# A change to a kernel

A Trainium2 kernel in Tile. Each change is traced through the code before it is run; then its result is given, and at the end why.

## The inputs

From the reference program:

~~~python
D_MODEL = 1024
BATCH = 1
SEQ = 512
DEPTH = 1
HEAD_DIM = 64
ATTN_HEADS = 8
DILATION_GROUPS = ((128, 1), (512, 4), (2048, 16))
N_GROUPS = len(DILATION_GROUPS)
ATTN_WIDTH = ATTN_HEADS * HEAD_DIM
QKV_WIDTH = N_GROUPS * ATTN_WIDTH
BLOCK = 128
ROPE_THETA = 10000.0
NEG_INF = -1e30
SSM_GROUP = 16
SSM_GROUPS = 32
SSM_WIDTH = SSM_GROUP * SSM_GROUPS
SSM_STATE = 64
DT_MIN = 1e-3
DT_MAX = 1e-1
N_BRANCH = 2
IN_WIDTH = 3 * QKV_WIDTH + SSM_WIDTH + N_BRANCH * D_MODEL
D_FF = -(-(8 * D_MODEL) // (3 * 256)) * 256
DN_ALPHA = (2.0 * DEPTH) ** 0.25
DN_BETA = (8.0 * DEPTH) ** -0.25
LN_EPS = 1e-5
kernel_name = "dilated_attn_s5_gated_hybrid_deepnorm"
~~~

The reference program's inputs, by name, type and shape:

~~~text
x: float32 [1, 512, 1024]
w_in: float32 [1, 1024, 7168]
b_gate: float32 [1, 2, 1024]
w_attn_br: float32 [1, 512, 1024]
w_ssm_br: float32 [1, 512, 1024]
w_out: float32 [1, 1024, 1024]
ssm_a_re: float32 [1, 32, 64]
ssm_a_im: float32 [1, 32, 64]
ssm_log_dt: float32 [1, 32]
ssm_b_re: float32 [1, 32, 64, 16]
ssm_b_im: float32 [1, 32, 64, 16]
ssm_c_re: float32 [1, 32, 16, 64]
ssm_c_im: float32 [1, 32, 16, 64]
ssm_d: float32 [1, 512]
w_glu: float32 [1, 512, 1024]
ln1_g: float32 [1, 1024]
ln1_b: float32 [1, 1024]
w_ff_gate: float32 [1, 1024, 2816]
w_ff_up: float32 [1, 1024, 2816]
w_ff_down: float32 [1, 2816, 1024]
ln2_g: float32 [1, 1024]
ln2_b: float32 [1, 1024]
~~~

## The kernel

This version passes the check below. Parts that the changes do not touch are left out, as marked.

~~~python
import math
from contextlib import ExitStack
import numpy as np
import concourse.bass as bass
import concourse.tile as tile
from concourse import mybir
F32 = mybir.dt.float32
F32R = mybir.dt.float32r
I32 = mybir.dt.int32
AF = mybir.ActivationFunctionType
ALU = mybir.AluOpType
P = 128
S = 512
D = 1024
KT = D // P
NTT = S // P
DFF = 2816
NFF = DFF // P
NH = 8
NPAIR = 4
NG = 32
NGP = 16
ALPHA = 2.0 ** 0.25
EPS = 1e-5
RND = 12582912.0
NEG = -1e30
AHEAD = 100
NLAST = 4
UNIT_U = 0
UNIT_QKV = 2
UNIT_GATE = 20
N_IN_UNITS = 28
def emit(ctx, tc, i, out, probe=None):
    nc = tc.nc
    pe, dve, act, pool, sp = nc.tensor, nc.vector, nc.scalar, nc.gpsimd, nc.sync
    cp = ctx.enter_context(tc.tile_pool(name="cp", bufs=1))
    wp = ctx.enter_context(tc.tile_pool(name="wp", bufs=2))
    ap_ = ctx.enter_context(tc.tile_pool(name="ap_", bufs=4))
    ps = ctx.enter_context(tc.tile_pool(name="ps", bufs=8, space=bass.MemoryType.PSUM))
    dr = ctx.enter_context(tc.tile_pool(name="dr", bufs=1, space=bass.MemoryType.DRAM))
    def bank(name):
        return ps.tile([P, 512], F32, tag="bank", name=name)
    def split(hi, lo, src, scale=None):
        if scale is None:
            act.copy(hi, src)
            dve.tensor_tensor(lo, src, hi.bitcast(F32), op=ALU.subtract)
        else:
            act.mul(hi, src, scale)
            dve.scalar_tensor_tensor(lo, src, scale, hi.bitcast(F32), op0=ALU.mult, op1=ALU.subtract)
    def weights(src, shape, name, slot=None):
        raw = wp.tile([P, 2048], F32, tag="wraw", name=f"{name}_raw")
        sp.dma_start(raw, src)
        k, c = shape
        res = []
        for u in range(2):
            if slot is None:
                hi = wp.tile([P, 1024], F32R, tag="whi", name=f"{name}_hi{u}", bufs=3)
                lo = wp.tile([P, 1024], F32R, tag="wlo", name=f"{name}_lo{u}", bufs=3)
            else:
                hl = slot(f"{name}_{u}", F32R)
                hi, lo = hl[:, 0:1024], hl[:, 1024:2048]
            with tc.high_priority(AHEAD):
                split(hi, lo, raw[:, 1024 * u : 1024 * (u + 1)])
            res.append((hi.rearrange("p (k c) -> p k c", k=k), lo.rearrange("p (k c) -> p k c", k=k)))
        return res
    def mm3(dst, a, b, first, last):
        pe.matmul(dst, a[0], b[0], start=first, stop=False)
        pe.matmul(dst, a[0], b[1], start=False, stop=False)
        pe.matmul(dst, a[1], b[0], start=False, stop=last)
    def act_pair(name):
        hi = [ap_.tile([P, 4, 512], F32R, tag="act", name=f"{name}_hi{j}") for j in range(2)]
        lo = [ap_.tile([P, 4, 512], F32R, tag="act", name=f"{name}_lo{j}") for j in range(2)]
        return hi, lo
    def kslice(pair, k, cols=slice(None)):
        return pair[0][k // 4][:, k % 4, cols], pair[1][k // 4][:, k % 4, cols]
    pa_ctx = ExitStack()
    pa = pa_ctx.enter_context(tc.tile_pool(name="pa", bufs=1))
    at = pa_ctx.enter_context(tc.tile_pool(name="at", bufs=2))
    def big(name, dt=F32):
        return pa.tile([P, 2048], dt, tag="big", name=name, bufs=9)
    def gat(name, dt=F32):
        return pa.tile([P, 2048], dt, tag="gat", name=name, bufs=4)
    warm = at.tile([P, 512], F32, tag="tv", name="warm")
    pool.memset(warm, 0.0)
    wb_ = bank("warm_b")
    for _ in range(5):
        pe.matmul(wb_, warm[:, 0:P], warm, start=True, stop=True)
    ident = cp.tile([P, P], F32, name="ident")
    xr = [wp.tile([P, 2048], F32, tag="wraw", name=f"x_raw{j}") for j in range(2)]
    xp = act_pair("x")
    small = pa.tile([P, 3, NGP], F32, name="small")
    act.dma_start(small, i["ssm_small"])
    wu0_raw = big("wu0_raw")
    for q in range(4):
        cs = slice(1024 * (q % 2), 1024 * (q % 2) + 1024)
        sp.dma_start(xr[q // 2][:, cs], i["xT"][:, 1024 * q : 1024 * q + 1024])
        if q < 2:
            act.dma_start(wu0_raw[:, cs], i["w_in"][UNIT_U][:, cs])
    wu0 = []
    for q in range(4):
        for e in range(2):
            k = 2 * q + e
            split(xp[0][k // 4][:, k % 4, :], xp[1][k // 4][:, k % 4, :], xr[q // 2][:, 512 * (k % 4) : 512 * (k % 4) + 512])
        if q < 2:
            hi = wp.tile([P, 1024], F32R, tag="whi", name=f"wu0_hi{q}", bufs=3)
            lo = wp.tile([P, 1024], F32R, tag="wlo", name=f"wu0_lo{q}", bufs=3)
            split(hi, lo, wu0_raw[:, 1024 * q : 1024 * (q + 1)])
            wu0.append(tuple(z.rearrange("p (k c) -> p k c", k=8) for z in (hi, lo)))
    rope = pa.tile([P, 2, 512], F32, name="rope")
    masks = pa.tile([P, 2, 256], F32, name="masks")
    bgate = pa.tile([P, 16], F32, name="bgate")
    prep = gat("prep")
    sm = prep[:, 0:1024].rearrange("p (a r e) -> p a r e", a=2, r=2)
    zt = prep[:, 1024:2048]
    dmat = pa.tile([P, 8, 16], F32, name="dmat")
    sp.dma_start(sm, i["ssm_bc"])
    sp.dma_start(dmat, i["dmat"])
    sp.dma_start(bgate, i["bgate"])
    sp.dma_start(ident, i["ident"])
    sp.dma_start(rope, i["rope"])
    sp.dma_start(masks, i["masks"])
    dve.tensor_scalar(bgate, bgate, 0.5, None, op0=ALU.mult)
    t16s = pa.tile([P, 12, NGP], F32, name="t16s")
    n16 = iter(range(12))
    def t16():
        return t16s[:, next(n16), :]
    def ts(o, a, s1, op0, s2=None, op1=None):
        if s2 is None:
            dve.tensor_scalar(o, a, s1, None, op0=op0)
        else:
            dve.tensor_scalar(o, a, s1, s2, op0=op0, op1=op1)
    def stt(o, a, s1, b, op0, op1):
        dve.scalar_tensor_tensor(o, a, s1, b, op0=op0, op1=op1)
    def tt(o, a, b, op):
        dve.tensor_tensor(o, a, b, op=op)
    def nearest(o, a, scale):
        ts(o, a, scale, ALU.mult)
        ts(o, o, RND, ALU.add)
        ts(o, o, RND, ALU.subtract)
    w0, w1, w2, w3, w4, w5 = (t16() for _ in range(6))
    wi = t16().bitcast(I32)
    def exp16(o, a):
        ts(w0, a, -160.0, ALU.max, 140.0, ALU.min)
# ... lines 144 to 190 left out
    are, aim, ldt = (small[:, j, :] for j in range(3))
    dtt, er, cr, ci, den = (t16() for _ in range(5))
    pw = pa.tile([P, 2, NGP, 9], F32, name="pw")
    pwr = pa.tile([P, 2, NGP, 8], F32, name="pwr")
    a8 = pa.tile([P, 2, NGP, 8], F32, name="a8")
# ... lines 196 to 219 left out
    tt(ci, ci, den, ALU.mult)
    def cmul(eng, dst_r, dst_i, ar, ai, br, bi, tmp, negi=False):
        eng.tensor_tensor(dst_r, ar, br, op=ALU.mult)
        eng.tensor_tensor(tmp, ai, bi, op=ALU.mult)
        eng.tensor_tensor(dst_r, dst_r, tmp, op=ALU.subtract)
        eng.tensor_tensor(dst_i, ar, bi, op=ALU.mult)
        eng.tensor_tensor(tmp, ai, br, op=ALU.mult)
        eng.tensor_tensor(dst_i, dst_i, tmp, op=ALU.add)
    def bc(a, n):
        return a.unsqueeze(2).broadcast_to([P, NGP, n])
    ptmp = pa.tile([P, NGP, 4], F32, name="ptmp")
    def powers(t, n0, base):
        s = slice(n0 + 1, 2 * n0 + 1)
        lim = min(t.shape[3], 2 * n0 + 1)
        s = slice(n0 + 1, lim)
        m = lim - n0 - 1
        cmul(dve, t[:, 0, :, s], t[:, 1, :, s], t[:, 0, :, 1 : m + 1], t[:, 1, :, 1 : m + 1],
             bc(t[:, 0, :, n0], m), bc(t[:, 1, :, n0], m), ptmp[:, :, :m])
    for n0 in (1, 2, 4):
        powers(pw, n0, None)
    dve.tensor_copy(a8[:, :, :, 1], pw[:, :, :, 8])
    for n0 in (1, 2, 4):
        powers(a8, n0, None)
    for j in range(8):
        dve.tensor_copy(pwr[:, :, :, j], pw[:, :, :, 8 - j])
    a64 = pa.tile([P, 2, NGP], F32, name="a64")
    cmul(dve, a64[:, 0], a64[:, 1], a8[:, 0, :, 7], a8[:, 1, :, 7], a8[:, 0, :, 1], a8[:, 1, :, 1], ptmp[:, :, 0])
    bb = pa.tile([P, 2, NGP, 16], F32, name="bb")
    btmp = zt[:, 0:256].rearrange("p (g h) -> p g h", g=NGP)
    b_raw = sm[:, 0].rearrange("p r (g h) -> p r g h", h=16)
    c_raw = sm[:, 1].rearrange("p r (g h) -> p r g h", h=16)
    cmul(pool, bb[:, 0], bb[:, 1], bc(cr, 16), bc(ci, 16), b_raw[:, 0], b_raw[:, 1], btmp)
    pwn = pa.tile([P, NGP, 8], F32, name="pwn")
    ts(pwn, pw[:, 1, :, 0:8], -1.0, ALU.mult)
    def outer(eng, dst, a, b, bn, gh, neg):
        nq = 1 if eng is pool else 2
        for q in range(nq):
            n = 8 // nq
            gs = slice(8 * gh + n * q, 8 * gh + n * (q + 1))
            ds = slice(n * q, n * (q + 1))
            sh = [P, n, 8, 16]
            if nq == 1:
                z = zt
            else:
                z = at.tile([P, 512], F32, tag="tv", name=f"z{gh}{q}{int(neg)}")
            z = z.rearrange("p (g j h) -> p g j h", g=n, j=8)
            ar, ai = (a[:, r, gs].unsqueeze(2).broadcast_to(sh) for r in range(2))
            br, bi = (b[:, r, gs, 0:8].unsqueeze(3).broadcast_to(sh) for r in range(2))
            dre, dim = dst[:, ds, 0], dst[:, ds, 1]
            eng.tensor_tensor(dre, ar, br, op=ALU.mult)
            eng.tensor_tensor(z, ai, bi, op=ALU.mult)
            eng.tensor_tensor(dre, dre, z, op=ALU.subtract)
            if neg:
                bm = bn[:, gs, 0:8].unsqueeze(3).broadcast_to(sh)
                eng.tensor_tensor(dim, ar, bm, op=ALU.mult)
            else:
                eng.tensor_tensor(dim, ar, bi, op=ALU.mult)
            eng.tensor_tensor(z, ai, br, op=ALU.mult)
            eng.tensor_tensor(dim, dim, z, op=ALU.subtract if neg else ALU.add)
    pmT = [None, None]
    zss = [None, None]
    ca = [None, None]
    def make_zs(gh):
        zss[gh] = gat(f"zs{gh}").rearrange("p (g r j h) -> p g r j h", g=8, r=2, j=8)
        outer((pool, dve)[gh], zss[gh], bb, pwr, None, gh, False)
    def make_ca(gh):
        t = gat(f"ca{gh}").rearrange("p (g r j h) -> p g r j h", g=8, r=2, j=8)
        outer((pool, dve)[gh], t, c_raw, pw, pwn, gh, True)
        ca[gh] = t.rearrange("p g r j h -> p g r (j h)")
    def make_pm(gh):
        pmT[gh] = big(f"pmT{gh}").rearrange("p (g r m) -> p g r m", g=8, r=2)
        zf = zss[gh].rearrange("p g r j h -> p (g r) (j h)")
        pf = pmT[gh].rearrange("p g r m -> p (g r m)")
        for q in range(4):
            b = bank(f"pt{gh}{q}")
            for e in range(4):
                pe.transpose(b[:, 128 * e : 128 * e + 128], zf[:, 4 * q + e, :], ident)
            act.copy(pf[:, 512 * q : 512 * (q + 1)], b)
    kdr = dr.tile([NG, 16, 240], F32, name="kdr")
    tm = [None, None]
    def make_k():
        zer = pa.tile([16, 1, 112], F32, name="zer")
        pool.memset(zer, 0.0)
        sp.dma_start(kdr.rearrange("g h e -> h g e")[:, :, 0:112], zer.broadcast_to([16, NG, 112]))
        ksb = big("ksb")[:, 0:1024].rearrange("p (a e) -> p a e", a=8)
        for q2 in range(2):
            b = bank(f"kb{q2}")
            for gq in range(4 * q2, 4 * q2 + 4):
                for q in range(4):
                    g = 4 * gq + q
                    gp, par = g // 2, g % 2
                    rows = slice(64 * par, 64 * par + 64)
                    for r in range(2):
                        pe.matmul(b[32 * q : 32 * q + 16, 128 * (gq % 4) : 128 * (gq % 4) + 128],
                                  bb[rows, r, gp, :], ca[gp // 8][rows, gp % 8, r, :],
                                  start=(r == 0), stop=(r == 1), tile_position=(64 * par, 32 * q))
            for q in range(4):
                rows = slice(32 * q, 32 * q + 16)
                act.copy(ksb[rows, 4 * q2 : 4 * q2 + 4, :], b[rows].rearrange("p (g e) -> p g e", g=4))
        for q in range(4):
            rows = slice(32 * q, 32 * q + 16)
            dve.tensor_tensor(ksb[rows, :, 0:16], ksb[rows, :, 0:16], dmat[rows], op=ALU.add)
            sp.dma_start(kdr.rearrange("(a q) h e -> q h a e", q=4)[q][:, :, 112:240], ksb[rows])
        for j in range(2):
            tm[j] = big(f"tm{j}").rearrange("p (g m) -> p g m", g=16)
        for j in range(8):
            for h in range(2):
                sp.dma_start(tm[h][16 * j : 16 * j + 16],
                             kdr.rearrange("g h e -> h g e")[:, 16 * h : 16 * h + 16, 16 * (7 - j) : 16 * (7 - j) + 128])
    def proj_unit(idx, name):
        return weights(i["w_in"][idx], (8, 128), name)
    def proj_tile(w, c, name):
        b = bank(name)
        for k in range(KT):
            mm3(b, (w[c][0][:, k, :], w[c][1][:, k, :]), kslice(xp, k), k == 0, k == KT - 1)
        return b
    udr = dr.tile([512, 512], F32, name="udr")
    ydr = dr.tile([512, 512], F32, name="ydr")
    ssm = {}
    def u_tile(w, un, c):
        if un == 0:
            if c == 1:
                return
            ssm["usb"] = big("usb").rearrange("p (q t) -> p q t", q=4)
            bs = [bank(f"pu0{e}") for e in range(2)]
            for kh in range(2):
                for e in range(2):
                    for k in range(4 * kh, 4 * kh + 4):
                        mm3(bs[e], (wu0[e][0][:, k, :], wu0[e][1][:, k, :]), kslice(xp, k), k == 0, k == KT - 1)
            for e in range(2):
                act.copy(ssm["usb"][:, e, :].rearrange("p (j c) -> p c j", j=8),
                         bs[e].rearrange("p (c j) -> p c j", j=8))
            return
        usb = ssm["usb"]
        b = proj_tile(w, c, f"pu{un}{c}")
        act.copy(usb[:, 2 * un + c, :].rearrange("p (j c) -> p c j", j=8),
                 b.rearrange("p (c j) -> p c j", j=8))
        if un == 1 and c == 1:
            sp.dma_start(udr.rearrange("(q p) t -> p q t", p=P), usb)
            ssm["ut"] = big("ut").rearrange("p (g c) -> p g c", g=NG)
            for j in range(8):
                sp.dma_start(ssm["ut"][16 * j : 16 * j + 16],
                             udr.rearrange("(g h) (j c) -> j h g c", h=16, j=8)[j])
    def state_inputs():
        ut = ssm["ut"]
        sst = big("sst").rearrange("p (r g c) -> p r g c", r=2, g=NGP)
        for r in range(2):
            for hf in range(2):
                b = bank(f"sb{r}{hf}")
                for gp in range(8 * hf, 8 * hf + 8):
                    for par in range(2):
                        pe.matmul(b[64 * par : 64 * par + 64, 64 * (gp % 8) : 64 * (gp % 8) + 64],
                                  pmT[hf][:, gp % 8, r, 64 * par : 64 * par + 64], ut[:, 2 * gp + par, :],
                                  start=True, stop=True)
                act.copy(sst[:, r, 8 * hf : 8 * hf + 8, :], b.rearrange("p (g c) -> p g c", g=8))
        sv = sst.rearrange("p r g (b s) -> p r g b s", s=8)
        c1, c2 = (zt[:, 256 * j : 256 * (j + 1)].rearrange("p (r g b) -> p r g b", r=2, g=NGP) for j in range(2))
        sh3 = [P, NGP, 8]
        m_r, m_i = (a8[:, r, :, 1].unsqueeze(2).broadcast_to(sh3) for r in range(2))
        for s in range(1, 8):
            lr, li = sv[:, 0, :, :, s - 1], sv[:, 1, :, :, s - 1]
            nr, ni = sv[:, 0, :, :, s], sv[:, 1, :, :, s]
            pool.tensor_tensor(c1[:, 0], lr, m_r, op=ALU.mult)
            pool.tensor_tensor(c1[:, 1], li, m_r, op=ALU.mult)
            pool.tensor_tensor(c2[:, 0], li, m_i, op=ALU.mult)
            pool.tensor_tensor(c2[:, 1], lr, m_i, op=ALU.mult)
            pool.tensor_tensor(nr, nr, c1[:, 0], op=ALU.add)
            pool.tensor_tensor(nr, nr, c2[:, 0], op=ALU.subtract)
            pool.tensor_tensor(ni, ni, c1[:, 1], op=ALU.add)
            pool.tensor_tensor(ni, ni, c2[:, 1], op=ALU.add)
        gx = pwr.rearrange("p r g j -> p r (g j)").rearrange("p r (b g) -> p r b g", g=NGP)
        pool.memset(gx[:, :, 0, :], 0.0)
        pool.tensor_copy(gx[:, :, 1, :], sv[:, :, :, 0, 7])
        e1 = pa.tile([P, 2, NGP], F32, name="e1")
        for b in range(1, 7):
            cmul(pool, gx[:, 0, b + 1], gx[:, 1, b + 1], gx[:, 0, b], gx[:, 1, b], a64[:, 0], a64[:, 1], e1[:, 0])
            pool.tensor_tensor(gx[:, :, b + 1, :], gx[:, :, b + 1, :], sv[:, :, :, b, 7], op=ALU.add)
        hst = gat("hst").rearrange("p (r g b s) -> p r g b s", r=2, g=NGP, b=8)
        hsh = [P, NGP, 8, 8]
        gr, gi = (gx[:, r].rearrange("p b g -> p g b").unsqueeze(3).broadcast_to(hsh) for r in range(2))
        qr, qi = (a8[:, r].unsqueeze(2).broadcast_to(hsh) for r in range(2))
        cmul(pool, hst[:, 0], hst[:, 1], gr, gi, qr, qi, zt.rearrange("p (g b s) -> p g b s", g=NGP, b=8))
        for r in range(2):
            pool.tensor_tensor(hst[:, r, :, :, 1:8], hst[:, r, :, :, 1:8], sv[:, r, :, :, 0:7], op=ALU.add)
        hf_ = hst.rearrange("p r g b s -> p r g (b s)")
        ssm["hf"] = hst.rearrange("p r g b s -> p r g (b s)")
    def ssm_out(q):
        if q == 0:
            ssm["ysb"] = big("ysb").rearrange("p (g c) -> p g c", g=NG)
        ysb, ut, hf_ = ssm["ysb"], ssm["ut"], ssm["hf"]
        b = bank(f"yb{q}")
        half, par = q // 2, q % 2
        rows = slice(64 * par, 64 * par + 64)
        for gl in range(8):
            g = 2 * (8 * half + gl) + par
            pe.matmul(b[:, 64 * gl : 64 * gl + 64], tm[g // 16][:, g % 16, :], ut[:, g, :],
                      start=(gl == 0), stop=False)
        for gl in range(8):
            gp = 8 * half + gl
            for r in range(2):
                pe.matmul(b[:, 64 * gl : 64 * gl + 64], ca[half][rows, gl, r, :], hf_[rows, r, gp, :],
                          start=False, stop=(r == 1 and gl == 7))
        y2 = at.tile([P, 512], F32, tag="sw", name=f"y2_{q}")
        act.square(y2, b)
        ts(y2, y2, 0.044715, ALU.mult, 1.0, ALU.add)
        tt(y2, y2, b, ALU.mult)
        act.activation(y2, y2, AF.Tanh, scale=math.sqrt(2.0 / math.pi))
        stt(ysb.rearrange("p (f g a) c -> p f a g c", f=2, a=2)[:, half, par],
            y2.rearrange("p (g c) -> p g c", g=8), 1.0, b.rearrange("p (g c) -> p g c", g=8), ALU.add, ALU.mult)
        if q == 3:
            yv = ydr.rearrange("(g h) (i c) -> i h g c", h=16, i=8)
            for j in range(8):
                sp.dma_start(yv[j], ysb[16 * j : 16 * j + 16])
            ssm["ych"] = big("ych")
            sp.dma_start(ssm["ych"].rearrange("p (q t) -> p q t", q=4), ydr.rearrange("(q p) t -> p q t", p=P))
    st = [pa.tile([P, 2, 4, NH], F32, name=f"st{j}") for j in range(2)]
    oa = [big(f"oa{j}").rearrange("p (q t) -> p q t", q=4) for j in range(2)]
    def qk_tile(dv, w, c, g, hp, name):
        b = proj_tile(w, c, f"p{name}{hp}")
        sw = at.tile([P, 512], F32, tag="sw", name=f"sw{name}{hp}")
        cq = at.tile([P, 512], F32, tag="cq", name=f"cq{name}{hp}")
        dve.stream_shuffle(sw, b, list(range(16, 32)) + list(range(16)))
        tt(cq, b, rope[:, 0, :], ALU.mult)
        (dve if g < 2 else pool).tensor_tensor(sw, sw, rope[:, 1, :], op=ALU.mult)
        if g == 0:
            tt(dv[:, hp, :], cq, sw, ALU.add)
        else:
            tt(dv[:, hp, :].rearrange("p (r n) -> p n r", r=4), cq.rearrange("p (n r) -> p n r", r=4),
               sw.rearrange("p (n r) -> p n r", r=4), ALU.add)
    def v_tile(dv, w, un, tt2, g, name):
        b = bank(f"p{name}{un}{tt2}")
        for th in range(2):
            tb = 2 * tt2 + th
            for k in range(KT):
                xh, xl = kslice(xp, k)
                if g == 0:
                    xh, xl = (z[:, 128 * tb : 128 * tb + 128] for z in (xh, xl))
                else:
                    xh, xl = (z.rearrange("p (n r) -> p r n", r=4)[:, tb, :] for z in (xh, xl))
                mm3(b[:, 256 * th : 256 * th + 256], (xh, xl),
                    (w[k // 4][0][:, k % 4, :], w[k // 4][1][:, k % 4, :]), k == 0, k == KT - 1)
        act.copy(dv[:, 2 * tt2 : 2 * tt2 + 2, 256 * un : 256 * un + 256], b.rearrange("p (b c) -> p b c", b=2))
    units = {}
    def attn_keys(kind, blk):
        if kind == 0:
            return [(qkv[0], kb) for kb in range(max(blk - 1, 0), blk + 1)]
        return [(qkv[1], blk), (qkv[2], blk)]
    def attn_scores(kind, h, b2):
        hp, hh = h // 2, h % 2
        rows = slice(64 * hh, 64 * hh + 64)
        sb = bank(f"s{kind}{h}{b2}")
        pts = []
# ... lines 472 to 489 left out
        for blk, ks, n, so, mk in pts:
            sx = at.tile([P, 256], F32, tag="sx", name=f"sx{kind}{h}{blk}")
            pt = at.tile([P, 256], F32, tag="pt", name=f"pt{kind}{h}{blk}")
# ... lines 493 to 497 left out
    def attn_turn(kind, h, b2):
# ... lines 499 to 504 left out
        tv = at.tile([P, 512], F32, tag="tv", name=f"tv{kind}{h}{b2}")
# ... lines 506 to 510 left out
        units[kind, h, b2] = pts, tv
    def attn_values(kind, h, b2):
        hp, hh = h // 2, h % 2
        pts, tv = units.pop((kind, h, b2))
# ... lines 515 to 526 left out
    def merge_stats():
        sel = at.tile([8, NPAIR, P], F32, tag="sw", name="sel")
# ... lines 529 to 531 left out
        for kind in range(2):
# ... lines 533 to 541 left out
        mg = at.tile([8, 512], F32, tag="sw", name="mg")
        zg = at.tile([8, 512], F32, tag="cq", name="zg")
        tt(mg, sts[0][0], sts[1][0], ALU.min)
        for kind in range(2):
# ... lines 546 to 550 left out
        selr = at.tile([8, NPAIR, P], F32R, tag="tv", name="selr")
# ... lines 552 to 554 left out
        for kind in range(2):
            tt(sts[kind][0], sts[kind][0], zg, ALU.mult)
            split(whl[kind][0], whl[kind][1], sts[kind][0])
        merged.update(sel=selr, w=whl)
        for n in ("h", "l"):
            merged[n] = big(f"at{n}", F32R).rearrange("p (q t) -> p q t", q=4)
    def merge_pair(hp):
        wb = [bank(f"wb{hp}{k}") for k in range(2)]
        for kind in range(2):
            for e in range(2):
                pe.matmul(wb[kind], merged["sel"][:, hp, :], merged["w"][kind][e], start=(e == 0), stop=(e == 1))
        tt(oa[0][:, hp, :], oa[0][:, hp, :], wb[0], ALU.mult)
        a1 = at.tile([P, 512], F32, tag="cq", name=f"a1{hp}")
        tt(a1.rearrange("p (n r) -> p n r", r=4), oa[1][:, hp, :].rearrange("p (r n) -> p n r", r=4),
           wb[1].rearrange("p (n r) -> p n r", r=4), ALU.mult)
        tt(a1, a1, oa[0][:, hp, :], ALU.add)
        split(merged["h"][:, hp, :], merged["l"][:, hp, :], a1)
    gts = [None] * 4
    def gate_tile(w, un, c):
        ch = 2 * un + c
        if ch % 4 == 0:
            gts[ch // 4] = gat(f"gt{ch // 4}").rearrange("p (q t) -> p q t", q=4)
        b = proj_tile(w, c, f"pg{ch}")
        act.activation(gts[ch // 4][:, ch % 4, :], b, AF.Tanh, bias=bgate[:, ch : ch + 1], scale=0.5)
    qkv = [None] * 3
    fill = {}
    def at_step(n, fn, *a):
        fill.setdefault(n, []).append((fn, a))
    steps = []
    for un in range(2):
        for c in range(2):
            steps.append(("u", un, c))
    for g in range(3):
        for which in ("k", "q", "v"):
            for un in range(2):
                for c in range(2):
                    steps.append((which, g, un, c))
    for un in range(8):
        for c in range(2):
            steps.append(("g", un, c))
    at_step(0, make_zs, 0)
    at_step(0, make_zs, 1)
    at_step(0, make_ca, 0)
    at_step(0, make_ca, 1)
    at_step(6, make_pm, 0)
    at_step(8, make_pm, 1)
    at_step(10, state_inputs)
    at_step(13, make_k)
    for q in range(4):
        at_step(21 + 2 * q, ssm_out, q)
    def weave(kind, order, first, num=1, den=1):
        n = len(order)
        for j in range(n + 2):
            sidx = first + j * num // den
            if 0 <= j - 2:
                at_step(sidx, attn_values, kind, *order[j - 2])
            if 0 <= j - 1 < n:
                at_step(sidx, attn_turn, kind, *order[j - 1])
            if j < n:
                at_step(sidx, attn_scores, kind, *order[j])
    order = [(2 * hp + hh, b2) for hp in range(NPAIR) for b2 in range(2) for hh in range(2)]
    weave(0, order, 17)
    weave(1, order, 39, 3, 4)
    gluin = {}
    def split_y():
        yh, yl = (big(f"y{n}", F32R) for n in ("h", "l"))
        split(yh, yl, ssm["ych"], 0.5)
        gluin["y"] = [z.rearrange("p (q t) -> p q t", q=4) for z in (yh, yl)]
    at_step(52, split_y)
    at_step(53, merge_stats)
    def weights_for(sidx):
        t = steps[sidx]
        if t[0] == "u":
            return proj_unit(UNIT_U + t[1], f"wu{t[1]}")
        if t[0] == "g":
            return proj_unit(UNIT_GATE + t[1], f"wg{t[1]}")
        which, g, un, _ = t
        idx = UNIT_QKV + 6 * g + 2 * "kqv".index(which) + un
        if which == "v":
            return weights(i["w_in"][idx], (4, 256), f"wv{g}{un}")
        return proj_unit(idx, f"w{which}{g}{un}")
    for n, t in enumerate(steps):
        if n % 2 == 0 and n > 0:
            w = weights_for(n)
        if t[0] == "u":
            u_tile(w if n > 1 else None, t[1], t[2])
        elif t[0] == "g":
            gate_tile(w, t[1], t[2])
        else:
            which, g, un, c = t
            if un == 0 and c == 0:
                dv = big(f"{which}{g}").rearrange("p (b c) -> p b c", b=4)
                if which == "k":
                    qkv[g] = [None, dv, None]
                else:
                    qkv[g][0 if which == "q" else 2] = dv
            if which == "v":
                v_tile(dv, w, un, c, g, f"v{g}")
            else:
                qk_tile(dv, w, c, g, 2 * un + c, f"{which}{g}")
        for fn, a in fill.get(n, ()):
            fn(*a)
    for n in sorted(m for m in fill if m >= len(steps)):
        for fn, a in fill[n]:
            fn(*a)
    gh_, gl_ = (big(f"g{n}", F32R).rearrange("p (q t) -> p q t", q=4) for n in ("h", "l"))
    for un in range(2):
        w = weights(i["w_glu"][un], (4, 256), f"wl{un}")
        for c in range(2):
            bs = []
            for e in range(2):
                b = bank(f"gl{un}{c}{e}")
                for k in range(4):
                    co = slice(128 * e, 128 * e + 128)
                    mm3(b, (w[c][0][:, k, co], w[c][1][:, k, co]), (gluin["y"][0][:, k, :], gluin["y"][1][:, k, :]), k == 0, k == 3)
                bs.append(b)
            th = at.tile([P, 512], F32, tag="sw", name=f"th{un}{c}")
            act.activation(th, bs[1], AF.Tanh, scale=0.5)
            stt(th, th, 1.0, bs[0], ALU.add, ALU.mult)
            split(gh_[:, 2 * un + c, :], gl_[:, 2 * un + c, :], th, 0.5)
            if un == 0:
                merge_pair(2 * c)
                merge_pair(2 * c + 1)
    mx = act_pair("mix")
    for un in range(2):
        wa = weights(i["w_abr"][un], (4, 256), f"wa{un}")
        ws = weights(i["w_sbr"][un], (4, 256), f"ws{un}")
        for c in range(4):
# ... lines 683 to 691 left out
            m2 = at.tile([P, 512], F32, tag="sw", name=f"m2{ch}")
            m1 = at.tile([P, 512], F32, tag="cq", name=f"m1{ch}")
# ... lines 694 to 700 left out
    pb = ctx.enter_context(tc.tile_pool(name="pb", bufs=1))
    bt = ctx.enter_context(tc.tile_pool(name="bt", bufs=2))
    def ffslot(name, dt=F32):
        return pb.tile([P, 2048], dt, tag="ff", name=name, bufs=11)
# ... lines 705 to 709 left out
    hn = pb.tile([P, NTT, D], F32, name="hn")
    epsb = pb.tile([P, 2], F32, name="epsb")
    pool.memset(epsb[:, 0:1], -0.5)
    def rstd(mv):
        ts(mv[:, 2:3], mv[:, 1:2], EPS, ALU.add)
        pool.tensor_tensor(mv[:, 3:4], mv[:, 2:3], epsb[:, 0:1], op=ALU.pow)
    def scaled(z, mv, g, b):
        stt(z, z, mv[:, 0:1], g, ALU.subtract, ALU.mult)
        stt(z, z, mv[:, 3:4], b, ALU.mult, ALU.add)
    bst1 = [bt.tile([P, 2, 6], F32, name=f"bsta{t}", bufs=1) for t in range(NTT)]
    hp_ = tuple([ffslot(f"h{n}{j}", F32R).rearrange("p (k t) -> p k t", k=4) for j in range(2)] for n in "hl")
    def wo_part(w, un, t):
        b = bank(f"wo{un}{t}")
        d = b[:, 0:256]
        for k in range(KT):
            mm3(d, kslice(mx, k, slice(128 * t, 128 * t + 128)),
                (w[k // 4][0][:, k % 4, :], w[k // 4][1][:, k % 4, :]), k == 0, k == KT - 1)
        cs = slice(256 * un, 256 * un + 256)
        stt(hn[:, t, cs], xn[t // 2][:, t % 2, cs], ALPHA, d, ALU.mult, ALU.add)
    def norm_h(t):
        mv = bt.tile([P, 4], F32, tag="mv", name=f"mva{t}")
        dve.bn_stats(bst1[t][:, 1, :], hn[:, t, 512:1024])
        dve.bn_aggr(mv[:, 0:2], bst1[t])
        rstd(mv)
        for j in range(2):
            cs = slice(512 * j, 512 * j + 512)
            scaled(hn[:, t, cs], mv, lnb[:, 0, cs], lnb[:, 1, cs])
    def turn_h(t):
        z = hn[:, t, :]
        tsl = slice(128 * t, 128 * t + 128)
        for j in range(2):
            b = bank(f"hb{t}{j}")
            for e in range(4):
                k = 4 * j + e
                pe.transpose(b[:, 128 * e : 128 * e + 128], z[:, 128 * k : 128 * k + 128], ident)
            split(hp_[0][j][:, :, tsl], hp_[1][j][:, :, tsl], b.rearrange("p (e c) -> p e c", e=4))
    for un in range(2):
# ... lines 747 to 753 left out
        for un in (2, 3):
# ... lines 755 to 761 left out
    def ff_weights(src, kk, name):
        raw = wp.tile([P, 2048], F32, tag="wraw", name=f"{name}_raw")
        sp.dma_start(raw, src)
        res = []
        for u in range(2):
            pl, nb = ((wp, 3), (pb, 2))[turn[0] % 5 >= 3]
            turn[0] += 1
            hi = pl.tile([P, 1024], F32R, tag="whi", name=f"{name}_hi{u}", bufs=nb)
            lo = pl.tile([P, 1024], F32R, tag="wlo", name=f"{name}_lo{u}", bufs=nb)
# ... lines 771 to 774 left out
    def ff_mm(f, e, cs):
        if (f, e) not in fb:
            fb[f, e] = bank(f"fg{f}{e}")
        for k in range(KT):
            mm3(fb[f, e][:, cs], (fw[f][e][0][:, k, :], fw[f][e][1][:, k, :]), kslice(hp_, k, cs), k == 0, k == KT - 1)
    def ff_gate(f):
        if f % 2 == 0:
# ... lines 782 to 784 left out
            else:
                slot = ap_.tile([P, 4, 512], F32R, tag="act", name=f"ff{f // 2}")
                ffs.append(slot.rearrange("p (e c) t -> p e c t", e=2))
        cur = ffs[-1]
        th = bt.tile([P, 512], F32, tag="fth", name=f"fth{f}")
        act.activation(th, fb[f, 0], AF.Tanh, scale=0.5)
# ... lines 791 to 793 left out
    first = [(0, 0), (0, 1), (1, 0), (1, 1)]
# ... lines 795 to 814 left out
    def down(w, k, t, e):
        f, c = k // 2, k % 2
        mm3(acc[t][e], (ffs[f][:, 0, c, 128 * t : 128 * t + 128], ffs[f][:, 1, c, 128 * t : 128 * t + 128]),
            (w[0][:, 0, 512 * e : 512 * e + 512], w[1][:, 0, 512 * e : 512 * e + 512]), k == 0, k == NFF - 1)
# ... lines 819 to 826 left out
    for t in range(NTT):
        z = hn[:, t, :]
        bst = bt.tile([P, 2, 6], F32, tag="bst", name=f"bstb{t}")
        mv = bt.tile([P, 4], F32, tag="mv", name=f"mvb{t}")
# ... lines 831 to 838 left out
        if t < NTT - 1:
            nm = bt.tile([P, 1], F32, tag="nm", name=f"nm{t}")
# ... lines 841 to 852 left out
    half = 32
# ... lines 854 to 863 left out
    prev, cur = j >= q, j <= q
# ... lines 865 to 868 left out
    for hp in range(NPAIR):
# ... lines 870 to 883 left out
    def units(m, nk, cols):
        k, c = m.shape
        t = m.reshape(k // (nk * P), nk, P, c // cols, cols).transpose(0, 3, 2, 1, 4)
        return np.ascontiguousarray(t.reshape(-1, P, nk * cols))
    def pairs(m, nk, cols):
        k, c = m.shape
        t = m.reshape(nk, P, c // (2 * cols), 2, cols).transpose(2, 1, 3, 0, 4)
        return t.reshape(-1, P, 2 * nk * cols)
# ... lines 892 to 894 left out
    def state(m):
        return m.reshape(NGP, 2, 64, *m.shape[2:]).transpose(1, 2, 0, *range(3, m.ndim + 1)).reshape(P, NGP, *m.shape[2:])
    are, aim = state(a["ssm_a_re"][0]), state(a["ssm_a_im"][0])
# ... lines 898 to 914 left out
def build(inputs, probe=None):
    import concourse.bacc as bacc
    a = {k: np.asarray(v) for k, v in inputs.items()}
    arrays = {f"in_{k}": np.ascontiguousarray(v) for k, v in {**layout(a), **constants()}.items()}
    nc = bacc.Bacc("TRN2", target_bir_lowering=False, num_devices=1)
    aps = {k[3:]: nc.dram_tensor(k, v.shape, mybir.dt.from_np(v.dtype), kind="ExternalInput").ap()
           for k, v in arrays.items()}
    out = nc.dram_tensor("out_dram", (S, D), F32, kind="ExternalOutput").ap()
    with tile.TileContext(nc) as tc:
        with ExitStack() as ctx:
            with tc.manual_schedule(engines={mybir.EngineType.PE}):
                emit(ctx, tc, aps, out, probe)
    return nc, arrays
def kernel(**inputs):
    from concourse.bass_utils import run_bass_kernel_spmd
    nc, arrays = build(inputs)
    r = run_bass_kernel_spmd(nc, [arrays], core_ids=[0])
    return np.asarray(r.results[0]["out_dram"]).reshape(1, S, D)
~~~

## The check

Each version is built for the chip and then run in the instruction-level simulator with its race detector on. The run must end, and the outputs must be finite and agree with the reference within bounds. A version can fail by a data race, a semaphore race, a deadlock, NaN or inf, wrong values, a read of memory that it has not written, or a refusal by the build. The simulator fills memory that was never written with NaN and refuses most reads of bytes that still belong to an earlier tile. Tile gives a tile its slot at its first write; tiles of one tag take their slots in the order in which the code first writes them, while other ready work may be reordered; a deadlock over slots is found when the kernel is built.

## Change 1, to the kernel above

~~~diff
--- before.py
+++ after.py
@@ -26,6 +26,7 @@
 NEG = -1e30
 AHEAD = 100
 NLAST = 4
+A0, A1 = 17.0, 39.5
 UNIT_U = 0
 UNIT_QKV = 2
 UNIT_GATE = 20
@@ -83,6 +84,8 @@
     warm = at.tile([P, 512], F32, tag="tv", name="warm")
     pool.memset(warm, 0.0)
     wb_ = bank("warm_b")
+    wact = at.tile([P, 1], F32, tag="wact", name="wact", bufs=1)
+    act.activation(wact, warm[:, 0:1], AF.Exp)
     for _ in range(5):
         pe.matmul(wb_, warm[:, 0:P], warm, start=True, stop=True)
     ident = cp.tile([P, P], F32, name="ident")
@@ -100,11 +103,13 @@
     for q in range(4):
         for e in range(2):
             k = 2 * q + e
-            split(xp[0][k // 4][:, k % 4, :], xp[1][k // 4][:, k % 4, :], xr[q // 2][:, 512 * (k % 4) : 512 * (k % 4) + 512])
+            with tc.high_priority():
+                split(xp[0][k // 4][:, k % 4, :], xp[1][k // 4][:, k % 4, :], xr[q // 2][:, 512 * (k % 4) : 512 * (k % 4) + 512])
         if q < 2:
             hi = wp.tile([P, 1024], F32R, tag="whi", name=f"wu0_hi{q}", bufs=3)
             lo = wp.tile([P, 1024], F32R, tag="wlo", name=f"wu0_lo{q}", bufs=3)
-            split(hi, lo, wu0_raw[:, 1024 * q : 1024 * (q + 1)])
+            with tc.high_priority():
+                split(hi, lo, wu0_raw[:, 1024 * q : 1024 * (q + 1)])
             wu0.append(tuple(z.rearrange("p (k c) -> p k c", k=8) for z in (hi, lo)))
     rope = pa.tile([P, 2, 512], F32, name="rope")
     masks = pa.tile([P, 2, 256], F32, name="masks")
@@ -282,10 +287,18 @@
     def make_zs(gh):
         zss[gh] = gat(f"zs{gh}").rearrange("p (g r j h) -> p g r j h", g=8, r=2, j=8)
         outer((pool, dve)[gh], zss[gh], bb, pwr, None, gh, False)
+    bb2 = prep[:, 0:512].rearrange("p (a g h) -> p a g h", a=2, h=16)
+    for r in range(2):
+        for par in range(2):
+            sp.dma_start(bb2[64 * r : 64 * r + 64, par], bb[64 * par : 64 * par + 64, r])
     def make_ca(gh):
         t = gat(f"ca{gh}").rearrange("p (g r j h) -> p g r j h", g=8, r=2, j=8)
         outer((pool, dve)[gh], t, c_raw, pw, pwn, gh, True)
-        ca[gh] = t.rearrange("p g r j h -> p g r (j h)")
+        ca[gh] = gat(f"cas{gh}").rearrange("p (a g e) -> p a g e", a=2, g=8)
+        tf = t.rearrange("p g r j h -> p r g (j h)")
+        for r in range(2):
+            for par in range(2):
+                sp.dma_start(ca[gh][64 * r : 64 * r + 64, par], tf[64 * par : 64 * par + 64, r])
     def make_pm(gh):
         pmT[gh] = big(f"pmT{gh}").rearrange("p (g r m) -> p g r m", g=8, r=2)
         zf = zss[gh].rearrange("p g r j h -> p (g r) (j h)")
@@ -308,11 +321,9 @@
                 for q in range(4):
                     g = 4 * gq + q
                     gp, par = g // 2, g % 2
-                    rows = slice(64 * par, 64 * par + 64)
-                    for r in range(2):
-                        pe.matmul(b[32 * q : 32 * q + 16, 128 * (gq % 4) : 128 * (gq % 4) + 128],
-                                  bb[rows, r, gp, :], ca[gp // 8][rows, gp % 8, r, :],
-                                  start=(r == 0), stop=(r == 1), tile_position=(64 * par, 32 * q))
+                    pe.matmul(b[32 * q : 32 * q + 16, 128 * (gq % 4) : 128 * (gq % 4) + 128],
+                              bb2[:, par, gp, :], ca[gp // 8][:, par, gp % 8, :],
+                              start=True, stop=True, tile_position=(0, 32 * q))
             for q in range(4):
                 rows = slice(32 * q, 32 * q + 16)
                 act.copy(ksb[rows, 4 * q2 : 4 * q2 + 4, :], b[rows].rearrange("p (g e) -> p g e", g=4))
@@ -328,9 +339,11 @@
                              kdr.rearrange("g h e -> h g e")[:, 16 * h : 16 * h + 16, 16 * (7 - j) : 16 * (7 - j) + 128])
     def proj_unit(idx, name):
         return weights(i["w_in"][idx], (8, 128), name)
-    def proj_tile(w, c, name):
+    def proj_tile(w, c, name, mid=None):
         b = bank(name)
         for k in range(KT):
+            if k == 4 and mid:
+                mid()
             mm3(b, (w[c][0][:, k, :], w[c][1][:, k, :]), kslice(xp, k), k == 0, k == KT - 1)
         return b
     udr = dr.tile([512, 512], F32, name="udr")
@@ -401,31 +414,29 @@
         cmul(pool, hst[:, 0], hst[:, 1], gr, gi, qr, qi, zt.rearrange("p (g b s) -> p g b s", g=NGP, b=8))
         for r in range(2):
             pool.tensor_tensor(hst[:, r, :, :, 1:8], hst[:, r, :, :, 1:8], sv[:, r, :, :, 0:7], op=ALU.add)
-        hf_ = hst.rearrange("p r g b s -> p r g (b s)")
-        ssm["hf"] = hst.rearrange("p r g b s -> p r g (b s)")
+        h2 = big("h2").rearrange("p (a g c) -> p a g c", a=2, g=NGP)
+        hf = hst.rearrange("p r g b s -> p r g (b s)")
+        for r in range(2):
+            for par in range(2):
+                sp.dma_start(h2[64 * r : 64 * r + 64, par], hf[64 * par : 64 * par + 64, r])
+        ssm["h2"] = h2
     def ssm_out(q):
         if q == 0:
             ssm["ysb"] = big("ysb").rearrange("p (g c) -> p g c", g=NG)
-        ysb, ut, hf_ = ssm["ysb"], ssm["ut"], ssm["hf"]
+        ysb, ut, h2 = ssm["ysb"], ssm["ut"], ssm["h2"]
         b = bank(f"yb{q}")
-        half, par = q // 2, q % 2
-        rows = slice(64 * par, 64 * par + 64)
         for gl in range(8):
-            g = 2 * (8 * half + gl) + par
-            pe.matmul(b[:, 64 * gl : 64 * gl + 64], tm[g // 16][:, g % 16, :], ut[:, g, :],
-                      start=(gl == 0), stop=False)
-        for gl in range(8):
-            gp = 8 * half + gl
-            for r in range(2):
-                pe.matmul(b[:, 64 * gl : 64 * gl + 64], ca[half][rows, gl, r, :], hf_[rows, r, gp, :],
-                          start=False, stop=(r == 1 and gl == 7))
+            g = 8 * q + gl
+            gp, par = g // 2, g % 2
+            d = b[:, 64 * gl : 64 * gl + 64]
+            pe.matmul(d, tm[g // 16][:, g % 16, :], ut[:, g, :], start=True, stop=False)
+            pe.matmul(d, ca[gp // 8][:, par, gp % 8, :], h2[:, par, gp, :], start=False, stop=True)
         y2 = at.tile([P, 512], F32, tag="sw", name=f"y2_{q}")
         act.square(y2, b)
         ts(y2, y2, 0.044715, ALU.mult, 1.0, ALU.add)
         tt(y2, y2, b, ALU.mult)
         act.activation(y2, y2, AF.Tanh, scale=math.sqrt(2.0 / math.pi))
-        stt(ysb.rearrange("p (f g a) c -> p f a g c", f=2, a=2)[:, half, par],
-            y2.rearrange("p (g c) -> p g c", g=8), 1.0, b.rearrange("p (g c) -> p g c", g=8), ALU.add, ALU.mult)
+        stt(ysb[:, 8 * q : 8 * q + 8, :].rearrange("p g c -> p (g c)"), y2, 1.0, b, ALU.add, ALU.mult)
         if q == 3:
             yv = ydr.rearrange("(g h) (i c) -> i h g c", h=16, i=8)
             for j in range(8):
@@ -434,8 +445,8 @@
             sp.dma_start(ssm["ych"].rearrange("p (q t) -> p q t", q=4), ydr.rearrange("(q p) t -> p q t", p=P))
     st = [pa.tile([P, 2, 4, NH], F32, name=f"st{j}") for j in range(2)]
     oa = [big(f"oa{j}").rearrange("p (q t) -> p q t", q=4) for j in range(2)]
-    def qk_tile(dv, w, c, g, hp, name):
-        b = proj_tile(w, c, f"p{name}{hp}")
+    def qk_tile(dv, w, c, g, hp, name, mid):
+        b = proj_tile(w, c, f"p{name}{hp}", mid)
         sw = at.tile([P, 512], F32, tag="sw", name=f"sw{name}{hp}")
         cq = at.tile([P, 512], F32, tag="cq", name=f"cq{name}{hp}")
         dve.stream_shuffle(sw, b, list(range(16, 32)) + list(range(16)))
@@ -446,9 +457,11 @@
         else:
             tt(dv[:, hp, :].rearrange("p (r n) -> p n r", r=4), cq.rearrange("p (n r) -> p n r", r=4),
                sw.rearrange("p (n r) -> p n r", r=4), ALU.add)
-    def v_tile(dv, w, un, tt2, g, name):
+    def v_tile(dv, w, un, tt2, g, name, mid):
         b = bank(f"p{name}{un}{tt2}")
         for th in range(2):
+            if th == 1:
+                mid()
             tb = 2 * tt2 + th
             for k in range(KT):
                 xh, xl = kslice(xp, k)
@@ -570,11 +583,11 @@
         tt(a1, a1, oa[0][:, hp, :], ALU.add)
         split(merged["h"][:, hp, :], merged["l"][:, hp, :], a1)
     gts = [None] * 4
-    def gate_tile(w, un, c):
+    def gate_tile(w, un, c, mid):
         ch = 2 * un + c
         if ch % 4 == 0:
             gts[ch // 4] = gat(f"gt{ch // 4}").rearrange("p (q t) -> p q t", q=4)
-        b = proj_tile(w, c, f"pg{ch}")
+        b = proj_tile(w, c, f"pg{ch}", mid)
         act.activation(gts[ch // 4][:, ch % 4, :], b, AF.Tanh, bias=bgate[:, ch : ch + 1], scale=0.5)
     qkv = [None] * 3
     fill = {}
@@ -592,36 +605,38 @@
     for un in range(8):
         for c in range(2):
             steps.append(("g", un, c))
-    at_step(0, make_zs, 0)
-    at_step(0, make_zs, 1)
-    at_step(0, make_ca, 0)
-    at_step(0, make_ca, 1)
-    at_step(6, make_pm, 0)
-    at_step(8, make_pm, 1)
-    at_step(10, state_inputs)
-    at_step(13, make_k)
+    at_step(0.5, make_zs, 0)
+    at_step(0.5, make_zs, 1)
+    at_step(0.5, make_ca, 0)
+    at_step(0.5, make_ca, 1)
+    at_step(6.5, make_pm, 0)
+    at_step(8.5, make_pm, 1)
+    at_step(10.5, state_inputs)
+    at_step(13.5, make_k)
     for q in range(4):
-        at_step(21 + 2 * q, ssm_out, q)
-    def weave(kind, order, first, num=1, den=1):
-        n = len(order)
-        for j in range(n + 2):
-            sidx = first + j * num // den
-            if 0 <= j - 2:
-                at_step(sidx, attn_values, kind, *order[j - 2])
-            if 0 <= j - 1 < n:
-                at_step(sidx, attn_turn, kind, *order[j - 1])
-            if j < n:
-                at_step(sidx, attn_scores, kind, *order[j])
+        at_step(23 + 2 * q, ssm_out, q)
+    def weave(kind, order, first, pitch, lag):
+        for j, o in enumerate(order):
+            n = first + math.floor(2 * j * pitch) / 2
+            at_step(n + 2 * lag, attn_values, kind, *o)
+            at_step(n + lag, attn_turn, kind, *o)
+            at_step(n, attn_scores, kind, *o)
     order = [(2 * hp + hh, b2) for hp in range(NPAIR) for b2 in range(2) for hh in range(2)]
-    weave(0, order, 17)
-    weave(1, order, 39, 3, 4)
+    weave(0, order, A0, 1.0, 1.0)
+    weave(1, order, A1, 0.75, 1.0)
+    for n in fill:
+        rank = {attn_values: 0, attn_turn: 1, attn_scores: 2}
+        fill[n].sort(key=lambda z: rank.get(z[0], 3))
     gluin = {}
     def split_y():
         yh, yl = (big(f"y{n}", F32R) for n in ("h", "l"))
         split(yh, yl, ssm["ych"], 0.5)
         gluin["y"] = [z.rearrange("p (q t) -> p q t", q=4) for z in (yh, yl)]
-    at_step(52, split_y)
-    at_step(53, merge_stats)
+    at_step(52.5, split_y)
+    at_step(53.5, merge_stats)
+    def run_fill(n):
+        for fn, a in fill.pop(n, ()):
+            fn(*a)
     def weights_for(sidx):
         t = steps[sidx]
         if t[0] == "u":
@@ -636,10 +651,12 @@
     for n, t in enumerate(steps):
         if n % 2 == 0 and n > 0:
             w = weights_for(n)
+        def mid(n=n):
+            run_fill(n)
         if t[0] == "u":
             u_tile(w if n > 1 else None, t[1], t[2])
         elif t[0] == "g":
-            gate_tile(w, t[1], t[2])
+            gate_tile(w, t[1], t[2], mid)
         else:
             which, g, un, c = t
             if un == 0 and c == 0:
@@ -649,14 +666,12 @@
                 else:
                     qkv[g][0 if which == "q" else 2] = dv
             if which == "v":
-                v_tile(dv, w, un, c, g, f"v{g}")
+                v_tile(dv, w, un, c, g, f"v{g}", mid)
             else:
-                qk_tile(dv, w, c, g, 2 * un + c, f"{which}{g}")
-        for fn, a in fill.get(n, ()):
-            fn(*a)
-    for n in sorted(m for m in fill if m >= len(steps)):
-        for fn, a in fill[n]:
-            fn(*a)
+                qk_tile(dv, w, c, g, 2 * un + c, f"{which}{g}", mid)
+        run_fill(n + 0.5)
+    for n in sorted(fill):
+        run_fill(n)
     gh_, gl_ = (big(f"g{n}", F32R).rearrange("p (q t) -> p q t", q=4) for n in ("h", "l"))
     for un in range(2):
         w = weights(i["w_glu"][un], (4, 256), f"wl{un}")
~~~

### Trace

1. Hunks in order.
 - `A0, A1` constants.
 - `wact`: new [P,1] tile in `at`, one ACT Exp of `warm`.
 - Two `tc.high_priority()` wrappers on the x and wu0 splits.
 - `bb2`: a view of `prep[:, 0:512]`, filled by four sp DMAs from `bb`.
 - `make_ca`: new tile `cas{gh}` of tag `gat` (bufs=4), four sp DMAs each.
 - `make_k`: one 128-row matmul instead of two 64-row ones.
 - `proj_tile`, `qk_tile`, `v_tile`, `gate_tile`: a `mid` callback in the middle of the tile.
 - `state_inputs`: new tile `h2` of tag `big` (bufs=9, unchanged), four DMAs.
 - `ssm_out`: q now covers groups 8q to 8q+7, two matmuls per group, start per group; contiguous `ysb` write.
 - Fill positions: half steps; `ssm_out` at 23, 25, 27, 29 instead of 21, 23, 25, 27; new `weave` and `run_fill`.

2. `wact` is [P,1] and reads `warm` after the memset. `warm` keeps its `tv` slot slightly longer and is then released. The priority wrappers alter order only. Closed.

3. Does `bb2` destroy live data? `prep[:, 0:512]` is `sm[:, 0]`, that is `b_raw`. Its only printed reader is the Pool `cmul` into `bb`, and the DMAs, later in the code, overwrite what it reads, so Tile makes them wait for it. `c_raw` is columns 512 to 1023 and `zt` is 1024 to 2047. Rows: `bb2[64r.., par]` takes `bb[64par.., r]`, so a column of the contraction holds r=0 above r=1 for one parity. Four DMAs write all 128 rows and both `par`. Closed.

4. Does the `gat` ring cycle? First writes: prep, zs0, zs1, ca0 fill four slots. cas0 is fifth and waits for zs0, freed by the transposes of `make_pm(0)` at 6.5. ca1 takes the slot of zs1 or ca0 (ca0 is free once the cas0 copies end), and cas1 the next. hst takes ca1's slot after its copy. PE reaches 6.5 and 8.5 without needing cas. gt0 to gt3 come at step 40 and later, when prep, hst and both cas are dead. No cycle there.

5. `make_k` contraction: bb2 and cas have the same r-over-64 order, so the sum over 128 rows equals the former two-matmul sum. Output rows 32q to 32q+15, `tile_position=(0, 32*q)`, matches start partitions 0 and 32q. Correct.

6. `ssm_out` flags: `start=True` on each group clears the written bits of the whole bank, as the Trainium skill's PSUM page says. Here each 64-column group is finished by its second matmul before the next `start`, and only bits are cleared, not data. The sums hold. `ysb[:, 8q:8q+8]` matches g = 8q+gl. Closed.

7. The `big` ring, nine slots, is what h2 enlarges. Is there room? First writes in code order with steps: wu0_raw(0), usb(0), ut(3), k0(4), pmT0(6.5), q0(8), pmT1(8.5), sst(10.5), h2(10.5), v0(12), ksb, tm0, tm1(13.5), k1(16), q1(20), oa0(22), ysb(23), v1(24), k2(28).
 By step 20 wu0_raw, usb, pmT0, pmT1, sst and ksb have died. Alive:
 - ut, read by `ssm_out` through q=3 (step 29);
 - h2, likewise through step 29;
 - tm0, read by q=0,1 (g<16), through step 25; tm1 through step 29;
 - k0, q0, v0, read by kind-0 attention (`attn_keys` returns `qkv[0]`), scores at 17 to 32, values at 19 to 34;
 - k1, for kind 1, from 39.5 on;
 - oa0, but only from step 22 on, when the left-out part of `attn_values` first writes it; the printed `merge_pair` reads it.
 Without oa0 that is eight at step 20. q1 is the ninth and oa0, at 22, the tenth.

8. Does oa0 wait resolvably? The earliest release is tm0, after `ssm_out(1)` at step 25. PE is scheduled manually, in code order. Steps 20 and 21 drain into `sw`/`cq` (bufs=2 each) and from there into q1, which has its slot. Steps 22 and 23 drain likewise. `ssm_out(0)` at 23 keeps yb0, since ysb comes after oa0 in the ring. Step 24 and 25 keep two pv banks, whose copies go to v1, later than oa0 in the ring. yb1 is the fourth held bank. Four of the eight remain for attention, so PE may perhaps get past 25; the bank use inside `attn_turn` and `attn_values` is left out.

9. Suppose it does. tm0's slot goes to oa0. Now alive: ut, h2, tm1, k0, q0, v0, k1, oa0, q1, again nine. ysb is next. Its write is `stt(ysb[...], y2, 1.0, b, ...)`, so yb0 and y2_0 are held until a slot comes. The next releases are ut, h2 and tm1, only after `ssm_out(3)` at step 29, or k0/q0 at 32.

10. Can PE reach the matmuls of `ssm_out(3)`? Held with ysb unslotted: yb0 and yb1, with y2_0 and y2_1 filling both `sw` slots; yb2 (its y2 has no `sw` slot); four v1 banks, one for each of steps 24 to 27, whose `act.copy(dv[...])` waits for v1, behind ysb. That is 7. Step 28's k2 tile takes the eighth, and its `stream_shuffle` needs `sw`, which is full. The attention fill at 28 and the tile of step 29 need a ninth bank, and yb3 one more. None of the eight can drain without ysb or v1, and those need PE to pass 29. A cycle.

11. Is the same count fatal before the change? Without h2, alive at 22 are ut, tm0, tm1, k0, q0, v0, k1, q1, ysb: exactly nine. oa0 (22) waits only until `ssm_out(1)` at 23, which frees tm0. v1 waits from 24 to 27 with four banks held, while yb2 and yb3 drain into ysb. This fits, so the count agrees with the passing code, and h2 is the tile too many.

12. Remaining places: `mid` in `v_tile` runs at th==1, with the half-written bank untouched by the fill. At 52.5 the last kind-1 values run before `split_y`, which is appended after them. `run_fill` pops each key, and the final loop takes only leftovers. `weave(1)` starts at 39.5, after v2's last tile at 39. No fault.

13. Weighing: data layout and arithmetic hold. The one fault is capacity: h2 in `big` with bufs=9, living from 10.5 to 29, makes oa0, then ysb and v1, wait on PE work that sits behind their own undrained PSUM banks. It does not depend on engine timing, since PE order and ring order are fixed. The only unseen premise is that `attn_values` writes oa0. The forecast is a slot deadlock, likely found at build.

Verdict before the run: it deadlocks (chance of passing: 10 in 100).

### Result

The version deadlocked.

~~~text
DeadlockException: Deadlock detected!
Tile ysb_1730 (needed by I-1753, InstTensorScalarPtr from kernel.py::138) is waiting for a slot of tag 'big' of pool 'pa' (bufs=9); all of that tag's slots are held by h2_990, k0_508, k1_1329, oa0_317, q0_678, q1_1525, tm1_1192, ut_489, v0_1036.
Tile y2_2_2096 (needed by I-2097, InstActivation from kernel.py::435) is waiting for a slot of tag 'sw' of pool 'at' (bufs=2); all of that tag's slots are held by y2_0_1748, y2_1_1918.
Tile pk20_2138 (needed by I-2139, InstMatmult from kernel.py::68) is waiting for a slot of tag 'bank' of pool 'ps' (bufs=8); all of that tag's slots are held by o02_2057, pv100_1783, pv101_1854, pv110_1959, pv111_2032, yb0_1731, yb1_1901, yb2_2079.
Tile wk21_hi1_2282 (needed by I-2284, InstTensorCopy from kernel.py::46) is waiting for a slot of tag 'whi' of pool 'wp' (bufs=3); all of that tag's slots are held by wk20_hi0_2129, wk20_hi1_2133, wk21_hi0_2278.
Tile wq21_raw_2498 (needed by I-2499, InstDMACopy from kernel.py::53) is waiting for a slot of tag 'wraw' of pool 'wp' (bufs=2); all of that tag's slots are held by wk21_raw_2276, wq20_raw_2393.
If the tiles on a line above must be live at the same time, raise bufs= for their tag or give some of them another tag.
  line 945, in kernel: nc, arrays = build(inputs)
  line 938, in build: with tile.TileContext(nc) as tc:
~~~

## Trying a fix

Steps 7 to 10 found that ysb lacks one of nine `big` slots, with h2 among the holders; the message adds that `pk20_2138` has no bank. The repair can take `h2` out of `big`; `gat` has `prep` dead after `make_k`, and its next tile, `gt0`, comes at step 40.

~~~diff
--- before.py
+++ after.py
@@ -415,5 +415,5 @@
         for r in range(2):
             pool.tensor_tensor(hst[:, r, :, :, 1:8], hst[:, r, :, :, 1:8], sv[:, r, :, :, 0:7], op=ALU.add)
-        h2 = big("h2").rearrange("p (a g c) -> p a g c", a=2, g=NGP)
+        h2 = gat("h2").rearrange("p (a g c) -> p a g c", a=2, g=NGP)
         hf = hst.rearrange("p r g b s -> p r g (b s)")
         for r in range(2):
~~~

In `gat`, `h2` follows `hst` and waits for `prep`, last read at 13.5; its readers start at 23. In `big`, `ysb` takes `tm0`'s slot after step 25, and `v1` waits for `ssm_out(3)` at 29. Until then four `pv` banks and one `o` bank stay held, leaving three for step 29's tile, attention and `yb3`. That is the tight count, since the attention lines are left out; no space is added. Chance of passing: 84 in 100.

The patched version passed the check.

The run confirms that with `h2` in `gat`, `state_inputs` and the four `ssm_out` calls can stay at 10.5 and 23 to 29; it was not run on a chip. The patch cures the fault and adds no order of its own beyond `h2` waiting for a `gat` slot until `make_k` is done with `bb2`. The forecast's one `o` bank is taken from `o02_2057` in the message; what holds such a bank lies in left-out attention lines, and a pass does not prove the count of three free banks.

## Why change 1 failed

The rule is in the message and in the check's notes: a tile waits while all slots of its tag are held, and a tag's tiles take slots in code order. Where a matmul must release the slot, the wait resolves only if PE, in its fixed order, can reach that matmul and finds a bank for each PSUM tile it must write on the way. Before the change no `h2` existed: `ssm_out` read `hst`, already in `gat`, directly, and the four calls ran two steps earlier, at 21 to 27.

On a chip. The build stops while the instructions are being ordered, so no program exists and nothing reaches a chip.

The trace in hindsight. The forecast was right. Steps 7, 9 and 10 decided it. Step 10 errs in "Step 28's k2 tile takes the eighth": o02 holds the eighth, and pk20 of step 28 is the tile refused. Step 13's "The only unseen premise is that `attn_values` writes oa0" is false: what keeps o02 held also rests on left-out lines, as step 8 half admitted. The result settles step 8's doubt, since oa0 did get a slot and tm0 is no longer among the holders. The patched version, which takes `h2` out of `big`, passed. No run showed a second fault.

To carry over. When a change adds a long-lived tile to a tag with fixed bufs, or delays the readers that free its neighbours, list the live tiles at each later first write. Then check whether the fixed-order PE work that frees a slot needs PSUM banks held by tiles waiting for that slot.
